# A change to a kernel

A Trainium2 kernel in raw Bass. Each change is traced through the code before it is run; then its result is given, and at the end why.

## The inputs

From the reference program:

~~~python
D_MODEL = 1024
BATCH = 1
SEQ = 1024
DEPTH = 1
DEC_BATCH = 1
DEC_SEQ = 64
PAST_LEN = 2048
CHUNK = 64
N_META = 16
EPS = 1e-6
D_POOL = D_MODEL // 2
POOL_WINDOWS = (2, 4, 8, 16)
N_POOL_GROUPS = len(POOL_WINDOWS)
POOL_GROUP_DIM = D_POOL // N_POOL_GROUPS
POOL_PAD = max(POOL_WINDOWS) - 1
GLA_HEADS = 4
GLA_DK = D_MODEL // 16
GLA_DV = D_MODEL // 8
D_QK = GLA_HEADS * GLA_DK
D_V = GLA_HEADS * GLA_DV
GATE_RANK = 16
GATE_TAU = 16.0
D_MIX = D_POOL + D_V
IN_SPLITS = (D_POOL, D_POOL + D_QK, D_POOL + 2 * D_QK, D_POOL + 2 * D_QK + D_V, D_POOL + 2 * D_QK + 2 * D_V)
D_IN = D_POOL + 2 * D_QK + 2 * D_V + GATE_RANK
N_GROUPS = 4
EXPERTS_PER_GROUP = 8
N_EXPERTS = N_GROUPS * EXPERTS_PER_GROUP
D_EXPERT = D_MODEL // 2
MOE_BLOCK = 128
kernel_name = 'hybrid_pool_gla_hiermoe_stream_step'
_drawn_inputs = setup_inputs
def setup_inputs(seed: int = 0) -> dict:
    key = jax.random.key(seed)
    ks = jax.random.split(key, 24)
    n = lambda i, shape: jax.random.normal(ks[i], shape, jnp.float32)
    return {
        'x_prompt': n(0, (BATCH, SEQ, D_MODEL)),
        'x_sample': n(1, (DEC_BATCH, DEC_SEQ, D_MODEL)),
        'state_pool': n(2, (DEPTH, DEC_BATCH, POOL_PAD, D_POOL)),
        'state_gla': n(3, (DEPTH, DEC_BATCH, GLA_HEADS, GLA_DK, GLA_DV)),
        'meta_tokens': n(4, (N_META, D_MODEL)),
        'norm_mix': 1.0 + 0.02 * n(5, (DEPTH, D_MODEL)),
        'w_in': n(6, (DEPTH, D_MODEL, D_IN)) * D_MODEL ** -0.5,
        'w_gate_up': n(7, (DEPTH, GATE_RANK, D_QK)) * GATE_RANK ** -0.5,
        'b_gate': 0.1 * n(8, (DEPTH, D_QK)),
        'w_pool': n(9, (DEPTH, N_POOL_GROUPS, POOL_GROUP_DIM, POOL_GROUP_DIM)) * POOL_GROUP_DIM ** -0.5,
        'pool_scale': 1.0 + 0.02 * n(10, (DEPTH, D_POOL)),
        'gla_norm': 1.0 + 0.02 * n(11, (DEPTH, D_V)),
        'w_out': n(12, (DEPTH, D_MIX, D_MODEL)) * D_MIX ** -0.5,
        'norm_ffn': 1.0 + 0.02 * n(13, (DEPTH, D_MODEL)),
        'w_router_group': n(14, (DEPTH, D_MODEL, N_GROUPS)) * D_MODEL ** -0.5,
        'b_router_group': 0.01 * n(15, (DEPTH, N_GROUPS)),
        'w_router_expert': n(16, (DEPTH, D_MODEL, N_EXPERTS)) * D_MODEL ** -0.5,
        'b_router_expert': 0.01 * n(17, (DEPTH, N_EXPERTS)),
        'w_expert_gate': n(18, (DEPTH, N_EXPERTS, D_MODEL, D_EXPERT)) * D_MODEL ** -0.5,
        'w_expert_up': n(19, (DEPTH, N_EXPERTS, D_MODEL, D_EXPERT)) * D_MODEL ** -0.5,
        'w_expert_down': n(20, (DEPTH, N_EXPERTS, D_EXPERT, D_MODEL)) * D_EXPERT ** -0.5,
        'norm_final': 1.0 + 0.02 * n(21, (D_MODEL,)),
    }
def setup_inputs(seed=0):
    import zlib
    import numpy as np
    out = dict(_drawn_inputs(seed))
    spreads = {}
    factors = {'gla_norm': 8.667,
     'b_router_group': 64.0,
     'b_router_expert': 5.051,
     'norm_final': 7.523,
     'pool_scale': 5.149,
     'norm_ffn': 2.994}
    for name, (base, spread) in spreads.items():
        noise = np.random.default_rng([zlib.crc32(name.encode()), seed]).standard_normal(out[name].shape)
        drawn = base * np.exp(spread * noise) if base else spread * noise
        out[name] = __import__('jax').numpy.asarray(drawn.astype(out[name].dtype))
    for name, factor in factors.items():
        out[name] = (out[name] * factor).astype(out[name].dtype)
    return out
~~~

## The kernel

This version passes the check below. Parts that the changes do not touch are left out, as marked.

~~~python
from contextlib import ExitStack
import concourse.bass as bass
from concourse import mybir
import numpy as np
F32 = mybir.dt.float32
BF16 = mybir.dt.bfloat16
I32 = mybir.dt.int32
ALU = mybir.AluOpType
ACT = mybir.ActivationFunctionType
AX = mybir.AxisListType
P = 128
D = 1024
KD = D // P
# ... lines 14 to 18 left out
TILES = (SAMPLE + PADS + META + SEQ) // P
EPS = 1e-6
D_POOL = D // 2
WINDOWS = (2, 4, 8, 16)
NG = len(WINDOWS)
HIST = max(WINDOWS) - 1
# ... lines 25 to 36 left out
NE = GROUPS * PER_GROUP
# ... lines 38 to 40 left out
BLOCK = 96
# ... lines 42 to 46 left out
EARLY_ROWS = PICK_ROWS - PICKS * P
OUT_ROWS = [SAMPLE] + [P] * (TILES - 1)
NO_ROW = 4096
# ... lines 50 to 55 stand in the diff
REST = D // 4
REST_AT = [(6, 0), (7, 0), (6, REST)]
assert TGS * TG == BLOCK == P - TG and 2 * OWN + REST == D
# ... lines 59 to 92 left out
class Steps:
# ... lines 94 to 106 left out
    def end(self):
        assert self.per in (None, self.n)
        self.per = self.n
def build(nc, x_all, state_pool, state_gla, norm_mix, w_in, w_gate_up, b_gate, w_pool, pool_scale, gla_norm, w_out,
          norm_ffn, w_router, b_router, w_eg, w_eu, w_ed, norm_final, const,
# ... lines 112 to 114 left out
    with ExitStack() as ctx:
# ... lines 116 to 119 left out
        bank = [ctx.enter_context(nc.psum_tensor(f"bank{n}", [P, 512], F32)) for n in range(8)]
# ... lines 121 to 137 left out
        ones_bf = sb("ones_bf", [P, P], BF16)
        before_bf = sb("before_bf", [P, P], BF16)
        causal_i = sb("causal_i", [P, P], I32)
        g_mix = sb("g_mix", [P, KD])
        g_ffn = sb("g_ffn", [P, KD])
        b_gate_sb = sb("b_gate_sb", [P, PAIRS])
        mix_scale = sb("mix_scale", [P, NG + HEADS])
        w_pool_sb = sb("w_pool_sb", [P, NG, P])
# ... lines 146 to 151 left out
        h_all = sb("h_all", [P, TILES, D])
        xs = sb("xs", [P, KD, P])
        xss = sb("xss", [P, 1])
# ... lines 155 to 175 left out
        pool_out = [q_wide[0:HIST, :, :].rearrange("p h n -> p (h n)"), sc[0:HIST, :, :].rearrange("p h n -> p (h n)")]
# ... lines 177 to 208 left out
        idx_f = sb("idx_f", [BLOCK, NE])
        idx_i = sb("idx_i", [BLOCK, NE], I32)
# ... lines 211 to 225 left out
        rows = [spare[0:BLOCK, 0:D], xs[0:BLOCK, :, :].rearrange("p k n -> p (k n)")]
# ... lines 227 to 234 left out
        assert NH <= 3 * P
# ... lines 236 to 244 left out
            return arena[:, n * D:(n + 1) * D]
        y1 = [lot(2 * i) for i in range(TILES)]
# ... lines 247 to 253 stand in the diff
            setup_dve setup_pool w_up_zero z_ready qk_ready ge_ready eb_ready enb_ready edec_ready u_ready er_ready v_ready kz_ready
            osq_ready rs_ready xs_ready hs_ready rexp_ready
            xnT_ready ga_ready cum_ready dec_ready qi_ready ki_ready kdec_ready sums_ready pooled_ready silu_ready
            mixp_ready mixo_ready h_added hnT_ready logits_ready routes_ready onehot_ready sc_ready sB_ready sA_ready idx_added
            u_kept own_added own_rstd_ready s_sample_ready pool_out_ready outs_stored idx_ready slots_ready
            parted dve_front dve_back dve_back_o dve_rank dve_once dve_moe dve_fin act_front act_back act_once act_fin history_kept pool_steps
# ... lines 260 to 268 left out
        y_in = [sem(f"y_in{i}") for i in range(TILES)]
        out_ready = [sem(f"out_ready{i}") for i in range(TILES)]
# ... lines 271 to 277 stand in the diff
        block = ctx.enter_context(nc.Block())
        @block.sync
        def _(sp):
# ... lines 281 to 317 stand in the diff
            with nc.allow_non_contiguous_dma("state of the sample"):
                for p in range(PAIRS):
# ... lines 320 to 340 left out
            sp.wait_ge(s["pool_out_ready"], 2)
            sp.dma_start(pool_sample, pool_out[0]).then_inc(s["outs_stored"], 16)
            sp.dma_start(pool_prompt, pool_out[1]).then_inc(s["outs_stored"], 16)
# ... lines 344 to 373 left out
        def _(pool):
            pool.memset(w_up_sb[:, :], 0.0).then_inc(s["w_up_zero"], 1)
# ... lines 376 to 389 left out
            pool.wait_ge(s["history_in"], 1)
# ... lines 391 to 393 left out
            def gather(t, b):
# ... lines 395 to 401 left out
                else:
                    index = rows_idx[b][:, :]
                    nc.gpsimd.tensor_copy(index, idx_i[:, bass.ds(e, 1)]).then_inc(s["row_idx_ready"], 1)
# ... lines 405 to 407 left out
            def scatter(t, b, first=False):
# ... lines 409 to 411 left out
                nc.gpsimd.tensor_copy(pick_idx[b][:, :], idx_i[:, bass.ds(e, 1)]).then_inc(s["pick_idx_ready"], 1)
# ... lines 413 to 423 left out
            pool.wait_ge(s["idx_ready"], 1)
# ... lines 425 to 455 left out
        def _(act):
            A = nc.scalar.activation
            front = Steps(act, s["act_front"])
            back = Steps(act, s["act_back"])
            once = Steps(act, s["act_once"])
            final = Steps(act, s["act_fin"])
            def rstd(steps, x, squares, out):
                steps.then(A(squares, x, ACT.Square, scale=D ** -0.5, accum_out=out))
                steps.then(A(out, out, ACT.Ln, bias=eps[:, 0:1]))
                steps(A(out, out, ACT.Exp, scale=-0.5))
                wait_parted(act, steps.sem, steps.base + steps.n, s["parted"])
            def x_scale(steps, i, first=False):
                x = h_all[:, bass.ds(i, 1), :]
# ... lines 469 to 475 stand in the diff
            def front_z(i, first=False):
                act.wait_ge(s["pe_z"], i + 1)
                if not first:
                    act.wait_ge(s["pe_gate"], i)
                A(z_sb[:, :], bank[3][:, 0:P], ACT.Copy).then_inc(s["z_ready"], 1)
            def front_gates(i, first=False):
# ... lines 482 to 484 left out
                A(qk[:, :, :, :].rearrange("p a b n -> p (a b n)"), bank[2][:, :], ACT.Copy).then_inc(s["qk_ready"], 1)
                act.wait_ge(s["ga_ready"], i + 1)
                front.then(A(ge[:, :, :], ga[:, :, :], ACT.Exp, scale=-1.0))
                A(ge[:, :, :], ge[:, :, :], ACT.Ln, bias=1.0).then_inc(s["ge_ready"], 1)
                act.wait_ge(s["cum_ready"], i + 1)
                A(eb[:, :, :].rearrange("p a n -> p (a n)"), cum[:, :], ACT.Exp, scale=1.0 / TAU).then_inc(s["eb_ready"], 1)
                A(enb[:, :, :].rearrange("p a n -> p (a n)"), cum[:, :], ACT.Exp, scale=-1.0 / TAU).then_inc(s["enb_ready"], 1)
                act.wait_ge(s["dec_ready"], i + 1)
                A(dec[:, :], dec[:, :], ACT.Exp, scale=1.0 / TAU).then_inc(s["edec_ready"], 1)
            def front_u(i, first=False):
                if not first:
                    act.wait_ge(s["pooled_ready"], i)
                    act.wait_ge(s["u_kept"], 1)
                    A(u_ext[:, :, 0:HIST], u_ext[:, :, P:P + HIST], ACT.Copy).then_inc(s["history_kept"], 1)
                    act.wait_ge(s["history_kept"], i)
                act.wait_ge(s["pe_u"], i + 1)
                A(u_ext[:, :, HIST:HIST + P], bank[4][:, :].rearrange("p (g n) -> p g n", g=NG), ACT.Copy).then_inc(s["u_ready"], 1)
            def front_r(i, first=False):
# ... lines 503 to 505 left out
                A(er[:, :, :].rearrange("p h n -> p (h n)"), bank[5][:, :], ACT.Exp, scale=-1.0).then_inc(s["er_ready"], 1)
            def front_pool(i, first=False, mix=mixT):
# ... lines 508 to 510 left out
                A(mix[:, 0:NG, :].rearrange("p g n -> p (g n)"), bank[4][:, :], ACT.Copy).then_inc(s["mixp_ready"], 1)
            def front_end(i, first=False):
# ... lines 513 to 515 left out
                A(v_sb[:, :], bank[6][:, :], ACT.Copy).then_inc(s["v_ready"], 1)
                act.wait_ge(s["pe_kT"], i + 1)
                A(kz[:, :], bank[2][:, 0:PAIRS * P], ACT.Copy).then_inc(s["kz_ready"], 1)
# ... lines 519 to 521 left out
                for r in range(2):
                    A(osq[:, r::2, :], o_of(r), ACT.Square).then_inc(s["osq_ready"], 1)
            def back_h(j, first=False):
# ... lines 525 to 528 left out
                h = h_all[:, bass.ds(j, 1), :]
                rstd(back, h.rearrange("p a n -> p (a n)"), hs[:, :, :].rearrange("p k n -> p (k n)"), hss[:, 0:1])
                A(hs[:, :, :], h.rearrange("t a (p k) -> t (a k) p", k=KD), ACT.Copy, scale=hss[:, 0:1]).then_inc(s["hs_ready"], 1)
# ... lines 532 to 534 left out
            def back_o(j, steps=back):
                act.wait_ge(s["pe_ones"], j + 1)
                flat = rs[:, :, :].rearrange("p h n -> p (h n)")
                steps.then(A(flat, bank[5][:, :], ACT.Ln, bias=eps[:, 0:1]))
                A(flat, flat, ACT.Exp, scale=-0.5).then_inc(s["rs_ready"], 1)
            def back_router(j):
                act.wait_ge(s["logits_ready"], j + 1)
                A(eG[:, :], dG[:, :], ACT.Exp, accum_out=rt[:, 8:9]).then_inc(s["rexp_ready"], 1)
                A(rt[:, 9:10], rt[:, 7:8], ACT.Exp).then_inc(s["rexp_ready"], 1)
            def body(i, first=False, last=False, second=False):
# ... lines 545 to 557 left out
                if first:
                    act.wait_ge(s["x1_in"], 16)
                if second:
                    act.wait_ge(s["x_rest_in"], 16)
# ... lines 562 to 574 left out
            def own_squares(half):
                act.wait_ge(s["own_added"], half + 1)
                once(A(er[:, :, :].rearrange("p h n -> p (h n)"), h_all[:, TILES - 1, half * 512:(half + 1) * 512], ACT.Square, scale=D ** -0.5,
# ... lines 578 to 580 left out
            act.wait_ge(s["x0_in"], 16)
            act.wait_ge(s["setup_dve"], 4)
# ... lines 583 to 589 stand in the diff
                body(i)
            body(TILES - 1, last=True)
            j = TILES - 1
            own_squares(0)
            once.then(A(ss_own[:, 0:1], ss_own[:, 0:1], ACT.Identity, bias=eps[:, 0:1]))
            back_router(j - 1)
            own_squares(1)
            once.then(A(ss_own[:, 2:3], ss_own[:, 1:2], ACT.Ln, bias=ss_own[:, 0:1]))
            A(ss_own[:, 2:3], ss_own[:, 2:3], ACT.Exp, scale=-0.5).then_inc(s["own_rstd_ready"], 1)
# ... lines 599 to 601 left out
            A(hs[:, :, :], h_all[:, j:j + 1, :].rearrange("t a (p k) -> t (a k) p", k=KD), ACT.Copy, scale=ss_own[:, 2:3]).then_inc(s["hs_ready"], 1)
# ... lines 603 to 607 left out
            def expert(t, b, first=False):
# ... lines 609 to 612 left out
                A(sig[:, 0:NH], bank[2 + b][:, 0:NH], ACT.Exp, scale=-1.0).then_inc(s["sig_ready"], 1)
# ... lines 614 to 616 left out
                for half in range(2):
                    A(ye[b][:, half * OWN:(half + 1) * OWN], bank[6 + half][0:BLOCK, 0:OWN], ACT.Copy).then_inc(s["ye_ready"], 1)
                for g, (n, c) in enumerate(REST_AT):
                    A(ye[b][g * TG:(g + 1) * TG, 2 * OWN:D], bank[n][BLOCK:P, c:c + REST], ACT.Copy).then_inc(s["ye_ready"], 1)
# ... lines 621 to 630 left out
            with act.If(n_x > 0):
                with act.Fori(0, EXTRA) as n:
                    with act.If(n < n_x):
                        act.wait_ge(s["x_pe"], 4 * n + 2)
                        A(sig[:, 0:NH], bank[2][:, 0:NH], ACT.Exp, scale=-1.0).then_inc(s["x_act"], 1)
                        act.wait_ge(s["x_pe"], 4 * n + 4)
                        for half in range(2):
                            A(ye[0][:, half * OWN:(half + 1) * OWN], bank[6 + half][0:BLOCK, 0:OWN], ACT.Copy).then_inc(s["x_act"], 1)
                        for g, (m, c) in enumerate(REST_AT):
                            A(ye[0][g * TG:(g + 1) * TG, 2 * OWN:D], bank[m][BLOCK:P, c:c + REST], ACT.Copy).then_inc(s["x_act"], 1)
                        wait_parted(act, s["x_stored"], 16 * n + 16, s["parted"])
            for i in range(TILES):
                act.wait_ge(s["fin_ready"], i + 1)
                r = OUT_ROWS[i]
                final.then(A(y2[i][0:r, :], y1[i][0:r, :], ACT.Square, scale=D ** -0.5, accum_out=fss[0:r, i:i + 1]))
                final.then(A(fss[0:r, i:i + 1], fss[0:r, i:i + 1], ACT.Ln, bias=eps[0:r, 0:1]))
                A(fss[0:r, i:i + 1], fss[0:r, i:i + 1], ACT.Exp, scale=-0.5).then_inc(s["frstd_ready"], 1)
        @block.vector
        def _(dve):
# ... lines 650 to 653 left out
            once = Steps(dve, s["dve_once"])
            V.memset(one_dv[:, :], 1.0 / DV).then_inc(s["setup_dve"], 1)
# ... lines 656 to 662 stand in the diff
            V.memset(idx_f[:, :], float(NO_ROW)).then_inc(s["idx_added"], 1)
            def x_turned(i, first=False):
                if not first:
                    dve.wait_ge(s["pe_v"], i)
                for half in range(2):
                    dve.wait_ge(s["pe_xT"], 2 * i + half + 1)
                    k = slice(half * KD // 2, (half + 1) * KD // 2)
                    V.tensor_tensor(xnT[:, k, :], bank[half][:, :].rearrange("p (k n) -> p k n", n=P),
                                    g_mix[:, k].unsqueeze(2).to_broadcast([P, KD // 2, P]), ALU.mult).then_inc(s["xnT_ready"], 1)
# ... lines 672 to 697 left out
            def front_pool(i, first=False):
# ... lines 699 to 701 left out
                else:
                    fix = con("count_fix").rearrange("p (g n) -> p g n", g=NG)
                    for g in range(NG):
                        w = (sum2 if g in (0, 2) else sum4)[:, g, HIST + P - META:HIST + P]
                        once.then(V.tensor_tensor(w, w, fix[:, g, :], ALU.mult))
                for g in range(NG):
                    src = sum2 if g in (0, 2) else sum4
                    ins = V.scalar_tensor_tensor(out=pooled[:, g, :], in0=src[:, g, HIST:], scalar=1.0 / WINDOWS[g],
                                                 in1=u_ext[:, g, HIST:], op0=ALU.mult, op1=ALU.subtract)
# ... lines 711 to 728 left out
            def front_gla(i, first=False):
# ... lines 730 to 739 left out
                if first:
                    update(s_sample, sA, CHUNK - 1, kv_bank[0], s["s_sample_ready"])
                    V.tensor_copy(u_keep[:, 0, :, :], u_ext[:, :, SAMPLE:SAMPLE + HIST]).then_inc(s["u_kept"], 1)
# ... lines 743 to 761 left out
            def back_turned(j, first=False):
                if not first:
                    dve.wait_ge(s["pe_router"], j)
                for half in range(2):
                    dve.wait_ge(s["pe_hT"], 2 * j + half + 1)
                    k = slice(half * KD // 2, (half + 1) * KD // 2)
                    V.tensor_tensor(hnT[:, k, :], bank[half][:, :].rearrange("p (k n) -> p k n", n=P),
                                    g_ffn[:, k].unsqueeze(2).to_broadcast([P, KD // 2, P]), ALU.mult).then_inc(s["hnT_ready"], 1)
# ... lines 770 to 781 left out
            def own_turned(half):
                if half == 0:
                    dve.wait_ge(s["pe_router"], TILES - 1)
                dve.wait_ge(s["pe_own_T"], half + 1)
                k = slice(half * KD // 2, (half + 1) * KD // 2)
                V.tensor_tensor(hnT[:, k, :], bank[4 + half][:, :].rearrange("p (k n) -> p k n", n=P),
                                g_ffn_own[:, k].unsqueeze(2).to_broadcast([P, KD // 2, P]), ALU.mult).then_inc(s["hnT_ready"], 1)
# ... lines 789 to 818 left out
            def back_weights(j):
                dve.wait_ge(s["rexp_ready"], 2 * j + 2)
                rank.then(V.tensor_scalar(rt[:, 4:5], rt[:, 9:10], 1.0, rt[:, 8:9], ALU.add, ALU.mult))
                rank.then(V.reciprocal(rt[:, 5:6], rt[:, 4:5]))
                gates = gate_all[:, bass.ds(j, 1), :].rearrange("p a k -> p (a k)")
                rank(V.tensor_copy(gates[:, 0:1], rt[:, 5:6]))
                rank(V.tensor_tensor(gates[:, 1:2], rt[:, 5:6], rt[:, 9:10], ALU.mult))
            def back_rank(j, first=False):
# ... lines 827 to 835 left out
                if not first:
                    dve.wait_ge(s["pe_idx"], j)
# ... lines 838 to 840 left out
            def last_rank(j):
                Mk = M[:, :, :, :].rearrange("p k g e -> p k (g e)")
                dve.wait_ge(s["pe_idx"], j)
# ... lines 844 to 857 left out
            def back_idx(j):
                dve.wait_ge(s["pe_idx"], j + 1)
                rank(V.tensor_scalar(token[:, :], token[:, :], float(PICKS * P), None, ALU.add))
                V.tensor_tensor(idx_f[:, :], idx_f[:, :], bank[7][0:BLOCK, 192:192 + NE], ALU.add).then_inc(s["idx_added"], 1)
            def body(i, first=False, last=False, second=False, third=False):
# ... lines 863 to 872 left out
                if ranking:
                    back_idx(i - 2)
                    back_weights(i - 2)
# ... lines 876 to 882 stand in the diff
                if not (first or last):
                    back_h(i - 1)
                    back_turned(i - 1, second)
                if not last:
                    x_turned(i + 1)
                front_gla(i, first)
# ... lines 889 to 898 stand in the diff
            body(2, third=True)
            assert (front.n, back.n) == (front.per, back.per)
            rank.per = rank.n
            with dve.Fori(3, TILES - 1) as i:
                body(i)
                assert (front.n, back.n, rank.n) == (front.per, back.per, rank.per)
            body(TILES - 1, last=True)
            V.tensor_copy(u_keep[:, 1, :, :], u_ext[:, :, P:P + HIST]).then_inc(s["u_kept"], 1)
# ... lines 907 to 914 left out
            own_turned(0)
            rank.begin(j - 1)
# ... lines 917 to 939 stand in the diff
                        dve.wait_ge(s["pe_eT"], e + 1)
                    k = slice(half * KD // 2, (half + 1) * KD // 2)
# ... lines 942 to 947 stand in the diff
                dve.wait_ge(s["sig_ready"], e + 1)
                moe.then(V.tensor_scalar(gs[:, 0:NH], sig[:, 0:NH], 1.0, None, ALU.add))
                moe.then(V.reciprocal(gs[:, 0:NH], gs[:, 0:NH]))
                moe.then(V.tensor_tensor(gs[:, 0:NH], bank[2 + b][:, 0:NH], gs[:, 0:NH], ALU.mult))
                for half in range(2):
                    dve.wait_ge(s["pe_u2"], 2 * e + half + 1)
                    part = slice(half * NH // 2, (half + 1) * NH // 2)
                    V.tensor_tensor(hid[b][:, part], bank[4 + half][:, 0:NH // 2], gs[:, part], ALU.mult).then_inc(s["hid_ready"], 1)
# ... lines 956 to 962 stand in the diff
                st = once.then
                st(V.tensor_tensor(over[:, :, :], counts[:, :].unsqueeze(2).to_broadcast([P, NE, EXTRA_PER_E]),
                                   con("block_edge").unsqueeze(1).to_broadcast([P, NE, EXTRA_PER_E]), ALU.is_gt))
                st(V.tensor_reduce(n_extra[:, :], over[:, :, :], AX.X, ALU.add))
                st(V.tensor_tensor_scan(upto[:, :], ones_bf[:, 0:NE], n_extra[:, :], 0.0, ALU.mult, ALU.add))
# ... lines 968 to 1022 left out
            with dve.If(n_x > 0):
                with dve.Fori(0, EXTRA) as n:
                    with dve.If(n < n_x):
# ... lines 1026 to 1032 left out
                        for half in range(2):
                            k = slice(half * KD // 2, (half + 1) * KD // 2)
                            step(V.tensor_tensor(rowsT[0][:, k, :], bank[half][:, 0:4 * BLOCK].rearrange("p (k n) -> p k n", n=BLOCK),
                                                 g_ffn[:, k].unsqueeze(2).to_broadcast([P, KD // 2, BLOCK]), ALU.mult))
# ... lines 1037 to 1043 left out
            def combine(i):
                dve.wait_ge(y_in[i], 16 * PICKS)
                r = OUT_ROWS[i]
                final.then(V.scalar_tensor_tensor(out=y1[i][0:r, :], in0=y1[i][0:r, :], scalar=gate_all[0:r, i, 0:1], in1=h_all[0:r, i, :],
# ... lines 1048 to 1060 left out
            normalize(TILES - 1)
        @block.tensor
        def _(pe):
# ... lines 1064 to 1072 stand in the diff
            def features(out, a, b):
                for k in range(KD):
                    last = mm(out, w_in_sb[:, k, a:b], xnT[:, k, :], start=k == 0, stop=k == KD - 1)
                return last
            def proj_z(i, first=False):
                if first:
                    pe.wait_ge(s["w_z_in"], 16)
                pe.wait_ge(s["xnT_ready"], 2 * i + 2)
                for n in range(KD // ZQ):
                    for q in range(ZQ):
                        k = q * (KD // ZQ) + n
                        last = mm(bank[3][q * ZC:(q + 1) * ZC, 0:P], w_in_sb[:, k, D_IN - ZC:D_IN], xnT[:, k, :],
                                  start=n == 0, stop=n == KD // ZQ - 1)
                last.then_inc(s["pe_z"], 1)
            def proj_qk_gate(i, first=False):
                if first:
                    pe.wait_ge(s["w_qk_in"], 16)
                else:
                    pe.wait_ge(s["sA_ready"], i)
                for m in range(2 * PAIRS):
                    last = features(bank[2][:, m * P:(m + 1) * P], Q0 + m * P, Q0 + (m + 1) * P)
                    if m == 0:
# ... lines 1095 to 1101 stand in the diff
                        gate.then_inc(s["pe_gate"], 1)
                last.then_inc(s["pe_qk"], 1)
            def proj_u(i, first=False):
                if first:
                    pe.wait_ge(s["w_u_in"], 16)
# ... lines 1107 to 1111 left out
            def proj_r(i, first=False):
                if first:
                    pe.wait_ge(s["w_r_in"], 16)
# ... lines 1115 to 1117 left out
            def proj_v(i, a, b, first=False):
                if first:
                    pe.wait_ge(s["w_v_in"], 16)
                for k in range(a, b):
                    last = mm(bank[6][:, :], xnT[:, k, :], w_in_sb[:, k, V0:R0], start=k == 0, stop=k == KD - 1)
                if b == KD:
                    last.then_inc(s["pe_v"], 1)
            def pool_mix(i):
                pe.wait_ge(s["pooled_ready"], i + 1)
                for g in range(NG):
                    last = mm(bank[4][:, g * P:(g + 1) * P], w_pool_sb[:, g, :], pooled[:, g, :], start=True, stop=True)
# ... lines 1129 to 1134 left out
            def half(n):
                return slice(n * CHUNK, (n + 1) * CHUNK)
            def scores(i):
# ... lines 1138 to 1141 left out
                for p in range(PAIRS):
                    for c in range(2):
                        for r in range(2):
                            last = mm(sc_bank[r][half(c), p * CHUNK:(p + 1) * CHUNK], k_i[half(r), p, half(c)], q_i[half(r), p, half(c)],
                                      start=True, stop=True)
                last.then_inc(s["pe_scores"], 1)
            def chunk_products(i):
                pe.wait_ge(s["v_ready"], i + 1)
                wait_parted(pe, s["kz_ready"], i + 1, s["parted"])
                for p in range(PAIRS):
                    for r in range(2):
                        h = 2 * p + r
                        for c in range(2):
                            last = mm(kv_bank[c][half(r), p * DV:(p + 1) * DV], kz[half(c), h * DK:(h + 1) * DK], v_sb[half(c), h * DV:(h + 1) * DV],
                                      start=True, stop=True)
                last.then_inc(s["pe_kv"], 1)
            def outputs(i, first=False):
                pe.wait_ge(s["sc_ready"], 4 * i + 4)
                for p in range(PAIRS):
                    for r in range(2):
                        h = 2 * p + r
                        mm(o_of(r)[:, p, :], v_sb[:, h * DV:(h + 1) * DV], sc[:, h, :], start=p == 0, stop=False, skip_group_check=True)
# ... lines 1164 to 1169 left out
                for p in range(PAIRS):
                    for c, state in ((0, sA), (1, sB)):
                        for d in range(2):
                            for r in range(2):
                                last = mm(o_of(r)[half(d), p, half(c)], state[half(r), p, half(d)], q_i[half(r), p, half(c)],
                                          start=False, stop=True, skip_group_check=True)
                last.then_inc(s["pe_o"], 1)
            def head_means(j):
                pe.wait_ge(s["osq_ready"], 2 * j + 2)
                mm(bank[5][:, :], one_dv[:, :], osq[:, :, :].rearrange("p h n -> p (h n)"), start=True, stop=True).then_inc(s["pe_ones"], 1)
            def out_step(n, k, out, mix):
                return mm(out[:, :], mix[:, k, :], w_out_sb[:, k, n * 512:(n + 1) * 512], start=k == 0, stop=k == KD - 1)
# ... lines 1182 to 1188 left out
            def turn_own(half):
                pe.wait_ge(s["own_added"], half + 1)
                for k in range(4):
                    c = (4 * half + k) * P
                    last = turn(bank[4 + half][:, k * P:(k + 1) * P], h_all[:, TILES - 1, c:c + P], P)
                last.then_inc(s["pe_own_T"], 1)
            def router_own(half):
                pe.wait_ge(s["hnT_ready"], 2 * TILES - 1 + half)
                for k in range(half * KD // 2, (half + 1) * KD // 2):
                    for q in range(4):
                        own = slice(q * TG, (q + 1) * TG)
                        last = mm(bank[1][own, 0:NL], hnT[:, k, own], w_r_own[:, k, :], start=k == 0, stop=k == KD - 1)
# ... lines 1201 to 1207 left out
            def router(j):
                pe.wait_ge(s["hnT_ready"], 2 * j + 2)
                pe.wait_ge(s["idx_added"], j + 1)
                for k in range(KD):
                    for q in range(4):
                        own = slice(q * TG, (q + 1) * TG)
                        last = mm(bank[7][own, 0:NL], hnT[:, k, own], w_r_sb[:, k, :], start=k == 0, stop=k == KD - 1)
                last.then_inc(s["pe_router"], 1)
            def ranks(j):
                pe.wait_ge(s["routes_ready"], j + 1)
                mm(bank[7][:, 64:64 + NE], before_bf[:, :], M_bf[:, :], start=True, stop=True)
                mm(bank[7][:, 128:128 + NE], ones_bf[:, :], M_bf[:, :], start=True, stop=True).then_inc(s["pe_rank"], 1)
            def mark(j):
                pe.wait_ge(s["onehot_ready"], j + 1)
                for k in range(PICKS):
                    last = mm(bank[7][0:BLOCK, 192:192 + NE], at_rank[:, k, :], M_tok[:, k, :], start=k == 0, stop=k == PICKS - 1)
                last.then_inc(s["pe_idx"], 1)
            def turn_history():
                for g in range(NG):
                    last = turn(bank[7][:, g * HIST:(g + 1) * HIST], pool_in[:, g * P:(g + 1) * P], HIST)
                last.then_inc(s["pe_hist_T"], 1)
            def body(i, first=False, second=False, last=False):
                ranking = not (first or second)
                proj_z(i, first)
                proj_qk_gate(i, first)
                if ranking:
# ... lines 1234 to 1240 stand in the diff
                proj_r(i, first)
                if not (first or last):
# ... lines 1243 to 1250 left out
                if not last:
                    if not first:
                        pe.wait_ge(s["hnT_ready"], 2 * i)
                    turn_x(i + 1)
# ... lines 1255 to 1259 left out
                    for k in range(KD):
                        out_step(0, k, bank[0], mixT)
# ... lines 1262 to 1271 stand in the diff
            body(TILES - 1, last=True)
            j = TILES - 1
# ... lines 1274 to 1286 left out
            for k in range(KD):
                done = out_step(1, k, bank[3], mixT_last)
                if k == 2:
                    turn_own(0)
# ... lines 1291 to 1305 stand in the diff
                for k in range(4):
# ... lines 1307 to 1312 stand in the diff
            pe.wait_ge(s["first_sel_ready"], 1)
            for half in range(2):
                for k in range(4):
                    last = mm(first_bank[half][:, k * BLOCK:(k + 1) * BLOCK], hs[:, 4 * half + k, :], first_sel, start=False, stop=True,
# ... lines 1317 to 1320 left out
            mark(j)
# ... lines 1322 to 1331 left out
            def up(out, w, b, blocks=range(KF), first=False):
                for n, m in enumerate(blocks):
                    for k in range(KD):
                        if first and n == 0 and k == KD // 2:
                            pe.wait_ge(s["eT_ready"], 2)
                        for q in range(STRIPS):
                            last = mm(out[q * SW:(q + 1) * SW, n * BLOCK:(n + 1) * BLOCK], w[:, k, m * P + q * SW:m * P + (q + 1) * SW],
                                      rowsT[b][:, k, :], start=k == 0, stop=k == KD - 1)
                return last
            def down(b):
                def tokens(k, g):
                    return hid[b][:, k * BLOCK + g * TG:k * BLOCK + (g + 1) * TG]
                def own(k, half):
                    for g in range(TGS):
                        last = mm(bank[6 + half][g * TG:(g + 1) * TG, 0:OWN], tokens(k, g), wd[b][:, k, half * OWN:(half + 1) * OWN],
                                  start=k == 0, stop=k == KF - 1)
                    return last
                def rest(k, g):
                    n, c = REST_AT[g]
                    return mm(bank[n][TGS * TG:P, c:c + REST], tokens(k, g), wd[b][:, k, 2 * OWN:D], start=k == 0 and c == 0,
# ... lines 1352 to 1359 left out
            def expert(t, b, last=False):
                e = 2 * t + b
                first = isinstance(e, int) and e == 0
                pe.wait_ge(s["eT_ready"], 1 if first else 2 * e + 2)
# ... lines 1364 to 1377 stand in the diff
            expert(0, 0)
            expert(0, 1)
# ... lines 1380 to 1387 left out
            with pe.If(n_x > 0):
                with pe.Fori(0, NP) as n:
                    pe.wait_ge(s["x_tab_dve"], TABLE_STEPS * n + TABLE_STEPS - 1)
                    mm(bank[7][0:BLOCK, 0:EXTRA], at_rank[:, 0, :], x_hi[:, :], start=True, stop=True).then_inc(s["x_tab_pe"], 1)
# ... lines 1392 to 1407 left out
def kernel(**inputs):
# ... lines 1409 to 1413 left out
    data = {
# ... lines 1415 to 1417 left out
        "norm_mix": a["norm_mix"][0],
# ... lines 1419 to 1421 left out
        "w_pool": a["w_pool"][0],
# ... lines 1423 to 1425 left out
        "norm_ffn": a["norm_ffn"][0],
# ... lines 1427 to 1442 left out
    for name, shape, _ in outs:
# ... lines 1444 to 1447 left out
~~~

## The check

Each version is built for the chip and then run in the instruction-level simulator with its race detector on. The run must end, and the outputs must be finite and agree with the reference within bounds. A version can fail by a data race, a semaphore race, a deadlock, NaN or inf, wrong values, a read of memory that it has not written, or a refusal by the build. The simulator fills memory that was never written with NaN and refuses most reads of bytes that still belong to an earlier tile.

## Change 1, to the kernel above

~~~diff
--- before.py
+++ after.py
@@ -50,6 +50,7 @@
 SPREAD = 16
 RUN = BLOCK // SPREAD
 BIG = 3.0e38
+START_BUSY, ROWS_BUSY, ROUTE_BUSY = 36, 40, 10
 TG = 32
 TGS = BLOCK // TG
 OWN = 3 * D // 8
@@ -247,7 +248,7 @@
         y2 = [lot(2 * i + 1) for i in range(TILES)]
         g_fin = lot(2 * TILES)
         fss = sb("fss", [P, TILES])
-        names = ("""consts_in first_small_in small_in history_in x0_in x1_in x_rest_in w_z_in w_qk_in w_u_in w_r_in w_v_in
+        names = ("""consts_in gate_small_in state_small_in late_small_in xs_half_ready history_in x0_in x1_in x_rest_in w_z_in w_qk_in w_u_in w_r_in w_v_in
             w_out_in w_out_scaled hn_stored
             pe_xT pe_z pe_gate pe_qk pe_u pe_r pe_v pe_pool pe_kT pe_scores pe_kv pe_o pe_ones pe_wout pe_hT
             pe_router pe_rank pe_idx first_idx_ready first_sel_ready first_rows_zero pe_half_out pe_own_T pe_first_rows pe_hist_T pe_small_T
@@ -271,7 +272,7 @@
         w_in_v = w_in.rearrange("(p k) n -> p k n", k=KD)
         ZQ = 4
         ZC = P // ZQ
-        SMALL, FIRST_SMALL = 13 + ZQ, 3 + ZQ
+        GATE_SMALL, STATE_SMALL, LATE_SMALL = 1 + ZQ, 4, 7
         TABLE_STEPS = 10
         X_STEPS = 6
         YE_STEPS = 2 + TGS
@@ -281,37 +282,43 @@
             x_tiles = x_all.rearrange("(t p) n -> p t n", p=P)
             sp.dma_start(h_all[:, 0, :], x_tiles[:, 0, :]).then_inc(s["x0_in"], 16)
             sp.dma_start(cst[:, :], const).then_inc(s["consts_in"], 16)
-            small = [
-                (g_mix[:, :], norm_mix.rearrange("(p k) -> p k", k=KD)),
-                (g_ffn[:, :], norm_ffn.rearrange("(p k) -> p k", k=KD)),
+            gate_small = [
                 (b_gate_sb[:, :], b_gate.rearrange("(g p) -> p g", p=P)),
                 *[(w_up_sb[q * ZC + ZC - RANK:(q + 1) * ZC, :], w_gate_up) for q in range(ZQ)],
+            ]
+            state_small = [
                 (pool_in, state_pool),
                 (sA[:, 0, :], state_gla[0:2].rearrange("h k v -> (h k) v")),
                 (sA[:, 1, :], state_gla[2:4].rearrange("h k v -> (h k) v")),
+                (w_pool_sb[:, :, :], w_pool.rearrange("g c d -> c g d")),
+            ]
+            late_small = [
                 (mix_scale[:, 0:NG], pool_scale.rearrange("(g p) -> p g", p=P)),
                 (mix_scale[:, NG:], gla_norm.rearrange("(g p) -> p g", p=P)),
-                (w_pool_sb[:, :, :], w_pool.rearrange("g c d -> c g d")),
+                (g_ffn[:, :], norm_ffn.rearrange("(p k) -> p k", k=KD)),
                 (w_r_sb[:, :, :], w_router.rearrange("(p k) n -> p k n", k=KD)),
                 (b_r_sb[:, :], b_router.partition_broadcast(P)),
                 (w_r_own[:, :, :], w_router.rearrange("(k p) n -> p k n", p=P)),
                 (g_ffn_own[:, :], norm_ffn.rearrange("(k p) -> p k", p=P)),
             ]
-            assert len(small) == SMALL
+            assert (len(gate_small), len(state_small), len(late_small)) == (GATE_SMALL, STATE_SMALL, LATE_SMALL)
             def load_w_in(name, a, b):
                 sp.dma_start(w_in_sb[:, :, a:b], w_in_v[:, :, a:b]).then_inc(s[name], 16)
             with nc.allow_non_contiguous_dma("vectors of a few elements per partition"):
-                sp.wait_ge(s["w_up_zero"], 1)
-                for out, src in small[:FIRST_SMALL]:
-                    sp.dma_start(out, src).then_inc(s["first_small_in"], 16)
+                sp.dma_start(g_mix[:, :], norm_mix.rearrange("(p k) -> p k", k=KD)).then_inc(s["consts_in"], 16)
                 load_w_in("w_z_in", D_IN - ZC, D_IN)
                 load_w_in("w_qk_in", Q0, V0)
+                sp.wait_ge(s["w_up_zero"], 1)
+                for out, src in gate_small:
+                    sp.dma_start(out, src).then_inc(s["gate_small_in"], 16)
                 load_w_in("w_u_in", U0, Q0)
-                for out, src in small[FIRST_SMALL:]:
-                    sp.dma_start(out, src).then_inc(s["small_in"], 16)
+                for out, src in state_small:
+                    sp.dma_start(out, src).then_inc(s["state_small_in"], 16)
                 load_w_in("w_r_in", R0, D_IN - ZC)
                 sp.dma_start(h_all[:, 1, :], x_tiles[:, 1, :]).then_inc(s["x1_in"], 16)
                 load_w_in("w_v_in", V0, R0)
+                for out, src in late_small:
+                    sp.dma_start(out, src).then_inc(s["late_small_in"], 16)
             sp.dma_start(w_out_sb, w_out.rearrange("(k p) n -> p k n", p=P)).then_inc(s["w_out_in"], 16)
             sp.dma_start(h_all[:, 2:, :], x_tiles[:, 2:, :]).then_inc(s["x_rest_in"], 16)
             sp.wait_ge(s["s_sample_ready"], 1)
@@ -469,7 +476,8 @@
                 if not first:
                     wait_parted(act, s["pe_xT"], 2 * i, s["parted"])
                 rstd(steps, x.rearrange("p a n -> p (a n)"), xs[:, :, :].rearrange("p k n -> p (k n)"), xss[:, 0:1])
-                A(xs[:, :, :], x.rearrange("t a (p k) -> t (a k) p", k=KD), ACT.Copy, scale=xss[:, 0:1]).then_inc(s["xs_ready"], 1)
+                k = slice(0, KD // 2 if first else KD)
+                A(xs[:, k, :], x.rearrange("t a (p k) -> t (a k) p", k=KD)[:, k, :], ACT.Copy, scale=xss[:, 0:1]).then_inc(s["xs_ready"], 1)
             def scale_w_out(a, b):
                 for k in range(a, b):
                     A(w_out_sb[:, k, :], w_out_sb[:, k, :], ACT.Copy, scale=mix_scale[:, k:k + 1]).then_inc(s["w_out_scaled"], 1)
@@ -583,7 +591,7 @@
             x_scale(once, 0, True)
             body(0, first=True)
             act.wait_ge(s["w_out_in"], 16)
-            act.wait_ge(s["small_in"], 16 * (SMALL - FIRST_SMALL))
+            act.wait_ge(s["late_small_in"], 16 * LATE_SMALL)
             scale_w_out(0, 2)
             body(1, second=True)
             with act.Fori(2, TILES - 1) as i:
@@ -656,7 +664,10 @@
             V.memset(ones_bf[:, :], 1.0).then_inc(s["setup_dve"], 1)
             V.memset(counts[:, :], 0.0).then_inc(s["setup_dve"], 1)
             V.memset(eps[:, :], EPS).then_inc(s["setup_dve"], 1)
-            dve.wait_ge(s["consts_in"], 16)
+            dve.wait_ge(s["act_once"], 3)
+            V.tensor_scalar(xs[:, KD // 2:, :], h_all[:, 0, :].rearrange("t (p k) -> t k p", k=KD)[:, KD // 2:, :], xss[:, 0:1], None,
+                            ALU.mult).then_inc(s["xs_half_ready"], 1)
+            dve.wait_ge(s["consts_in"], 32)
             V.tensor_copy(before_bf[:, :], con("before")).then_inc(s["setup_dve"], 1)
             V.tensor_copy(causal_i[:, :], con("causal")).then_inc(s["setup_dve"], 1)
             V.tensor_copy(token[:, :], con("pick")).then_inc(s["setup_dve"], 1)
@@ -876,7 +887,7 @@
                 if first:
                     dve.wait_ge(s["pe_hist_T"], 1)
                     V.tensor_copy(u_ext[:, :, 0:HIST], bank[7][:, 0:NG * HIST].rearrange("p (g n) -> p g n", g=NG)).then_inc(s["history_in"], 1)
-                    dve.wait_ge(s["small_in"], 16 * (SMALL - FIRST_SMALL))
+                    dve.wait_ge(s["state_small_in"], 16 * STATE_SMALL)
                     dve.wait_ge(s["history_in"], 1)
                 front_pool(i, first)
                 front_silu(i)
@@ -889,10 +900,11 @@
                 front_state(i, first)
                 if not (first or last):
                     back_route(i - 1, second)
-            dve.wait_ge(s["first_small_in"], 16 * FIRST_SMALL)
             x_turned(0, True)
+            dve.wait_ge(s["gate_small_in"], 16 * GATE_SMALL)
             body(0, first=True)
             front.per = front.n
+            dve.wait_ge(s["late_small_in"], 16 * LATE_SMALL)
             body(1, second=True)
             assert front.n == front.per
             back.per = back.n
@@ -917,23 +929,17 @@
             back_weights(j - 1)
             back_rank(j - 1)
             own_added(1)
-            own_turned(1)
             back_idx(j - 1)
             dve.wait_ge(s["idx_added"], TILES)
             V.tensor_copy(first_idx[:, :], idx_f[:, 0:1]).then_inc(s["first_idx_ready"], 1)
+            own_turned(1)
             back.begin(j)
             back_route(j, last=True)
             rank.begin(j)
             last_rank(j)
-            dve.wait_ge(s["pe_idx"], TILES)
-            V.tensor_tensor(idx_i[:, :], idx_f[:, :], bank[7][0:BLOCK, 192:192 + NE], ALU.add).then_inc(s["idx_ready"], 1)
-            back_weights(j)
-            dve.wait_ge(s["pe_small_T"], 1)
-            for n in range(2):
-                V.tensor_copy(pool_out[n], bank[4 + 2 * n][0:HIST, :]).then_inc(s["pool_out_ready"], 1)
             moe = Steps(dve, s["dve_moe"])
-            def rows_turned(e, b):
-                for half in range(2):
+            def rows_turned(e, b, halves=range(2)):
+                for half in halves:
                     if isinstance(e, int) and e == 0 and half == 0:
                         dve.wait_ge(s["pe_first_rows"], 1)
                     else:
@@ -942,6 +948,14 @@
                     got = first_bank[half] if isinstance(e, int) and e == 0 else bank[half]
                     V.tensor_tensor(rowsT[b][:, k, :], got[:, 0:4 * BLOCK].rearrange("p (k n) -> p k n", n=BLOCK),
                                     g_ffn[:, k].unsqueeze(2).to_broadcast([P, KD // 2, BLOCK]), ALU.mult).then_inc(s["eT_ready"], 1)
+            rows_turned(0, 0, [0])
+            rows_turned(0, 0, [1])
+            dve.wait_ge(s["pe_idx"], TILES)
+            V.tensor_tensor(idx_i[:, :], idx_f[:, :], bank[7][0:BLOCK, 192:192 + NE], ALU.add).then_inc(s["idx_ready"], 1)
+            back_weights(j)
+            dve.wait_ge(s["pe_small_T"], 1)
+            for n in range(2):
+                V.tensor_copy(pool_out[n], bank[4 + 2 * n][0:HIST, :]).then_inc(s["pool_out_ready"], 1)
             def expert(t, b, last=False):
                 e = 2 * t + b
                 moe.begin(e)
@@ -956,7 +970,6 @@
                 moe.end()
                 if not last:
                     rows_turned(e + 1, 1 - b)
-            rows_turned(0, 0)
             expert(0, 0)
             expert(0, 1)
             def slots():
@@ -1064,9 +1077,14 @@
             mm = nc.tensor.matmul
             def turn(out, src, n):
                 return nc.tensor.transpose(out, src, ident[0:n, 0:n])
-            def turn_x(i):
+            def keep_busy(n):
+                for _ in range(n):
+                    mm(bank[3][:, 0:P], ones_bf[:, :], ones_bf[:, :], start=True, stop=True)
+            def turn_x(i, first=False):
                 pe.wait_ge(s["xs_ready"], i + 1)
                 for half in range(2):
+                    if first and half == 1:
+                        pe.wait_ge(s["xs_half_ready"], 1)
                     for k in range(4):
                         last = turn(bank[half][:, k * P:(k + 1) * P], xs[:, 4 * half + k, :], P)
                     last.then_inc(s["pe_xT"], 1)
@@ -1095,7 +1113,7 @@
                         if not first:
                             head_means(i - 1)
                         if first:
-                            pe.wait_ge(s["first_small_in"], 16 * FIRST_SMALL)
+                            pe.wait_ge(s["gate_small_in"], 16 * GATE_SMALL)
                         pe.wait_ge(s["z_ready"], i + 1)
                         for g in range(PAIRS):
                             gate = mm(bank[3][:, (1 + g) * P:(2 + g) * P], w_up_sb[:, g * P:(g + 1) * P], z_sb[:, :], start=True, stop=True)
@@ -1234,7 +1252,7 @@
                     ranks(i - 2)
                 proj_u(i, first)
                 if first:
-                    pe.wait_ge(s["small_in"], 16 * (SMALL - FIRST_SMALL))
+                    pe.wait_ge(s["state_small_in"], 16 * STATE_SMALL)
                     turn_history()
                 if ranking:
                     mark(i - 2)
@@ -1262,10 +1280,13 @@
                 elif not first:
                     router(i - 1)
                 outputs(i, first)
-            pe.wait_ge(s["consts_in"], 16)
-            turn_x(0)
+            pe.wait_ge(s["setup_dve"], 2)
+            keep_busy(START_BUSY)
+            pe.wait_ge(s["consts_in"], 32)
+            turn_x(0, True)
             pe.wait_ge(s["setup_dve"], 7)
             body(0, first=True)
+            pe.wait_ge(s["late_small_in"], 16 * LATE_SMALL)
             body(1, second=True)
             with pe.Fori(2, TILES - 1) as i:
                 body(i)
@@ -1291,15 +1312,16 @@
                 if k == 5:
                     ranks(j - 1)
             done.then_inc(s["pe_half_out"], 1)
+            mark(j - 1)
             router_own(0)
             turn_own(1)
-            mark(j - 1)
             router_own(1).then_inc(s["pe_router"], 1)
             pe.wait_ge(s["u_kept"], 2)
             for n in range(2):
                 for g in range(NG):
                     last = turn(bank[4 + 2 * n][0:HIST, g * P:(g + 1) * P], u_keep[:, n, g, :], P)
             last.then_inc(s["pe_small_T"], 1)
+            keep_busy(ROWS_BUSY)
             pe.wait_ge(s["setup_pool"], 3)
             pe.wait_ge(rows_in[0], 16)
             for half in range(2):
@@ -1307,6 +1329,7 @@
                     c = (4 * half + k) * P
                     mm(first_bank[half][:, k * BLOCK:(k + 1) * BLOCK], rows[0][:, c:c + P], ident[0:BLOCK, 0:BLOCK], start=k == 0, stop=False,
                        skip_group_check=True)
+            keep_busy(ROUTE_BUSY)
             pe.wait_ge(s["idx_added"], TILES)
             ranks(j)
             pe.wait_ge(s["hs_ready"], TILES)
@@ -1364,14 +1387,14 @@
                 pe.wait_ge(g_in[b], 16 * t + 16)
                 up(bank[2 + b], wg[b], b, first=first).then_inc(s["pe_g"], 1)
                 pe.wait_ge(u_in[b], 16 * t + 16)
+                if first:
+                    pe.wait_ge(s["pool_out_ready"], 2)
                 for half in range(2):
                     up(bank[4 + half], wu[b], b, HALVES[half]).then_inc(s["pe_u2"], 1)
                 if not last:
                     turn_rows(e + 1, 1 - b, 16 * (t + b) + 16)
                 pe.wait_ge(d_in[b], 16 * t + 16)
                 pe.wait_ge(s["hid_ready"], 2 * e + 2)
-                if first:
-                    pe.wait_ge(s["pool_out_ready"], 2)
                 if not (isinstance(t, int) and e == 0):
                     pe.wait_ge(s["ye_ready"], YE_STEPS * e)
                 down(b).then_inc(s["pe_d"], 1)
~~~

### Trace

1. Hunks in diff order.
- Constants: `START_BUSY, ROWS_BUSY, ROUTE_BUSY = 36, 40, 10`.
- Names: `first_small_in` and `small_in` go; `gate_small_in`, `state_small_in`, `late_small_in` and `xs_half_ready` come.
- Counts become 5, 4 and 7.
- SP: `g_mix` goes on `consts_in`; the small loads form three groups.
- ACT: the Copy of the first `x_scale` writes `xs` blocks 0..3 only; the wait before `scale_w_out` becomes `late_small_in`.
- DVE start: writes `xs` blocks 4..7, then waits `consts_in` 32.
- DVE bodies: state, gate and late waits.
- DVE tail: `own_turned(1)` after `first_idx`; `rows_turned(0, 0)` before `idx_i`, `back_weights(j)` and `pool_out`.
- PE: `keep_busy` into bank 3, a half wait in `turn_x`, gate, state and late waits, `mark(j - 1)` earlier.
- PE expert 0: the `pool_out_ready` wait moves ahead of banks 4 and 5.

2. Counts. `gate_small` is `b_gate_sb` plus four copies of `w_up_sb`: 5, so 80. `state_small` is `pool_in`, two `sA` and `w_pool_sb`: 4, so 64. `late_small` is two `mix_scale`, `g_ffn`, `w_r_sb`, `b_r_sb`, `w_r_own` and `g_ffn_own`: 7, so 112. With `g_mix` the total is 17, the old `13+ZQ`. Each wait asks for the full sum; the Trainium skill's DMA page warns that, when two DMAs in flight share a semaphore, a smaller count can pass before one of them has fully landed.

3. Could `consts_in` be met by the wrong DMA? Two DMAs raise it to 32. The printed waits, on DVE and PE, are both 32, so both must have landed. Left-out Pool or ACT lines might wait on it; they are not printed.

4. Who reads each group first?
- `g_mix`: `x_turned(0)`, after the 32 wait.
- `w_up_sb`: the PE gate matmul, after `gate_small_in` 80. The loads still follow `w_up_zero`.
- `b_gate_sb`: DVE waits 80 before `body(0)`.
- `pool_in`: PE `turn_history`, after 64. `w_pool_sb` in `pool_mix` and `sA` in `outputs` come later on PE; DVE waits 64 before `front_pool`.
- `g_ffn`, `b_r_sb`: first used by `back_turned(0)` and `back_route(0)` in `body(1)`, after DVE's 112.
- `w_r_sb`: `router(0)` in PE `body(1)`, after 112.
- `mix_scale`: ACT waits 112 before `scale_w_out(0, 2)`.
- `w_r_own`, `g_ffn_own`: the tail.
SP's only wait before these loads is `w_up_zero`, Pool's first instruction, so no wait closes a cycle.

5. The split of `xs`. Is `xss` final when DVE reads it? `rstd` runs three counted steps, Square, Ln and Exp, on `once`, so `act_once` 3 is the completed Exp. Square's scratch write over all of `xs` is step 1, so it precedes DVE's write. ACT then writes blocks 0..3 and DVE 4..7, which are disjoint. `h_all` tile 0 is ordered through ACT's `x0_in` wait.

6. Could the start deadlock? ACT needs `setup_dve` 4. The increments are `one_dv` 1, `ones_bf` 2, `counts` 3, `eps` 4, all before DVE's wait on `act_once`; then `before` 5, `causal` 6, `token` 7. No cycle.

7. Shapes of the new DVE instruction: out `xs[:, 4:, :]` is [128,4,128]; in is h_all row 0 viewed `t k p`, sliced to [128,4,128] with element step 8; the scalar is [128,1] fp32. All are SBUF, partitions from dim 0, legal. The ACT slice has matching shapes, [128,4,128] first and [128,8,128] later.

8. Reuse of `xs` and `xss`. PE's second half waits `xs_half_ready` 1, then `pe_xT` reaches 2. ACT's `x_scale(1)` waits `pe_xT` 2 before Square or `xss`, so DVE's reads and writes are finished. Closed.

9. First `keep_busy`. It reads `ones_bf`, and `setup_dve` 2 covers that memset because DVE is strict FIFO. It makes 36 matmuls of 128x128x128 into `bank[3][:, 0:P]`, bf16 in and fp32 out, start and stop both set. `proj_z` then writes bank 3 with `start=n == 0` in each quadrant; PSUM writes from PE land in issue order. ACT reads only after `pe_z` 1. The full 128 rows are used on both sides, so the row-tile hazard does not apply.

10. `keep_busy(ROWS_BUSY)`: does bank 3 still hold the last out-projection half? `out_step(1, k, bank[3], mixT_last)` filled it. `own_added(1)` consumes that half, and `turn_own(1)` waits `own_added` 2 before PE reaches `keep_busy`. Further, `router_own(1)` waits for `own_turned(1)`, which follows `own_added(1)` on DVE. The body of `own_added` is left out, but its last half is done by then.

11. `keep_busy(ROUTE_BUSY)` falls while groups in `first_bank` are open (`stop=False`). A start in bank 3 clears that whole bank's bits, as the Trainium skill's PSUM page states. Is bank 3 one of them? The definition of `first_bank` is left out. Banks 1, 4, 6 and 7 hold logits, pool rows and ranks there, which leaves 0, 2, 3 and 5. Nothing printed puts bank 3 in it; this stays open.

12. The tail swap. PE: `done`, `mark(j - 1)`, `router_own(0)`, `turn_own(1)`, `router_own(1)`. DVE: `own_turned(0)`, `back_weights`, `back_rank`, `own_added(1)`, `back_idx`, `first_idx`, `own_turned(1)`. `mark(j - 1)` needs `onehot_ready` from `back_rank`, which needs `ranks(j - 1)`, issued at k 5. `own_added(1)` needs `pe_half_out`, raised before `mark`. `back_idx` needs `mark`. `own_turned(1)` needs `turn_own(1)`, which needs `own_added` 2. Every edge points backward; no cycle. Bank 7 is written by `mark` only after its one-hot, as before.

13. `rows_turned(0, 0)` earlier. DVE now blocks on `pe_first_rows` 1 and `pe_eT` 1 before `pe_idx`. Can PE get there without the steps that DVE postponed? PE needs, among others, `idx_added` TILES, `hs_ready` TILES and `first_sel_ready`. In the passing order DVE waited for `mark(j)`, which sits after the `first_sel_ready` wait, directly after `last_rank`; so `first_sel_ready` cannot depend on `idx_i`, `back_weights(j)` or `pool_out`. The exact increments, lines 1317 to 1320, are left out, but that loop ends before `mark(j)`. No deadlock is shown.

14. `rowsT[0]` is now written while `mark(j)` may still read `at_rank` and `M_tok`. An overlap of `rowsT` with those is a question; its allocation is left out, and no printed line aliases them.

15. PSUM of expert 0. `eT_ready` no longer implies `pool_out` is finished, so `up(bank[4 + half])` could overwrite bank 4 under DVE's copy. The moved `pe.wait_ge(s["pool_out_ready"], 2)` stands before it, and bank 6 in `down` follows. Bank 2 is written while DVE reads banks 7, 4 and 6: different banks. `turn_rows(1)` goes to banks 0 and 1 after both halves, since `up` waits `eT_ready` 2. The postponed copies need `mark(j)` and `pe_small_T`, both already issued by PE, and stand behind `back_weights(j)` with its `rexp_ready` wait, so the new wait is likely met.

16. `idx_ready` comes later; Pool merely waits longer. `back_weights(j)` still has its `rexp_ready` wait and its `rank` order, with no `rank` step between.

17. Weighing. No certain fault appears. The riskiest new access is `up(bank[4 + half])` against the `pool_out` copy, closed by the moved `pool_out_ready` wait. The `xs` half is closed by `xs_half_ready`. What remains open is unprinted: `first_bank`, the place of `rowsT`, and other waits on `consts_in`. The forecast is that it passes.

Verdict before the run: it passes the check (chance of passing: 82 in 100).

### Result

The version passed the check.

## Why change 1 passed

A near version failed with a data race:

~~~text
PsumBankConflict: PSUM bank conflict (core 0): PE WRITE(bank4) and the earlier DVE READ(bank4) both use PSUM bank 4, partitions 0-31, and nothing orders them: the earlier instruction is DVE instruction #642 and engine PE is only synchronized with DVE instructions through #636.
Prior Instruction I-1746 : DVE TensorCopy wait:S[pe_small_T]>=1 out=[dt.float32@q_wide_set:[[512, 15], [1, 512]]] in=[dt.float32@bank4_set:[[512, 15], [1, 512]]]  update:S[pool_out_ready]++1
[cut]
~~~

From that version to this one:

~~~diff
--- before.py
+++ after.py
@@ -1388,4 +1388,6 @@
                 up(bank[2 + b], wg[b], b, first=first).then_inc(s["pe_g"], 1)
                 pe.wait_ge(u_in[b], 16 * t + 16)
+                if first:
+                    pe.wait_ge(s["pool_out_ready"], 2)
                 for half in range(2):
                     up(bank[4 + half], wu[b], b, HALVES[half]).then_inc(s["pe_u2"], 1)
@@ -1394,6 +1396,4 @@
                 pe.wait_ge(d_in[b], 16 * t + 16)
                 pe.wait_ge(s["hid_ready"], 2 * e + 2)
-                if first:
-                    pe.wait_ge(s["pool_out_ready"], 2)
                 if not (isinstance(t, int) and e == 0):
                     pe.wait_ge(s["ye_ready"], YE_STEPS * e)
~~~

The change moves `rows_turned(0, 0, [0])` and `[1]` ahead of the two `V.tensor_copy(pool_out[n], bank[4 + 2 * n][0:HIST, :])` copies. In the passing kernel those copies came first on the in-order DVE queue, so `up`'s wait on `eT_ready` 2 also implied that they were done. After the move it no longer does, and `up(bank[4 + half], ...)` of expert 0 writes bank 4 while nothing orders it behind the copy.

The line that keeps it right is `pe.wait_ge(s["pool_out_ready"], 2)`, now placed before the loop that fills banks 4 and 5. The near version had it further down, before `down`. Its message names the pair: a PE write to bank4 and the earlier DVE TensorCopy that waits `pe_small_T` and updates `pool_out_ready` (#642), with PE synchronized with DVE only through #636, likely the second half of `rows_turned`. The two hunks only move that wait.

The moved wait does not hang: PE issues what raises `pe_idx` to TILES and `pe_small_T` to 1 before expert 0. The copies also stand behind `back_weights(j)`, which waits for ACT's `rexp_ready`; the lines that raise it for the last tile are left out, and the completed run bears out that it comes.

The rule is the PSUM page's: two engines may not access one bank and quadrant at once, reads included; the message applies it. The near version was not run on a chip.

The trace in hindsight. The forecast was right. Step 15 decided it: it saw that `eT_ready` no longer covers the `pool_out` copies and named the moved wait as the line that closes this. 

Step 11 left `first_bank` open, and its list of remaining banks is a guess by elimination; the pass shows that the busy matmuls in bank 3 spoiled no result in the simulator. Step 14 left the place of `rowsT` open; the race detector found nothing there. Step 3's doubt about unprinted waits on `consts_in` is settled in the same way. Step 12 took `own_added(1)`'s need of `pe_half_out` from unprinted lines, and step 13 rests on increments of the `first_sel` loop that are not printed; the completed run bears out that no deadlock arises. None of this is settled for a chip.

To carry over. When instructions on one queue are reordered, check every semaphore wait that covered a moved instruction only because a later increment on that queue came after it, and see that the explicit wait now stands before the first write to the same PSUM bank.
